# A change to a kernel

A Trainium2 kernel in Tile for eight cores. Each change is traced through the code before it is run; then its result is given, and at the end why.

## The inputs

From the reference program:

~~~python
D_MODEL = 2048
BATCH = 1
SEQ = 512
DEPTH = 2
N_MIXERS = 2
N_A_LAYERS = (DEPTH + 1) // 2
N_B_LAYERS = DEPTH // 2
EPS = 1e-6
EXPAND = 2
CHUNK = 128
A_WIDTH = EXPAND * D_MODEL
A_GROUPS = 16
A_GROUP_DIM = A_WIDTH // A_GROUPS
B_HEAD_DIM = 128
B_HEADS = D_MODEL // B_HEAD_DIM
B_WIDTH = B_HEADS * B_HEAD_DIM
Q_BLOCK = 128
FORGET_BIAS_MEAN = 3.0
kernel_name = "hybrid_gmlp_fox_interleaved"
_drawn_inputs = setup_float32
def setup_float32(seed: int = 0) -> dict:
    key = jax.random.key(0)
    ks = jax.random.split(key, 13)
    f32 = jnp.float32
    x = jax.random.normal(ks[0], (BATCH, SEQ, D_MODEL), f32)
    a_norm_g = 1.0 + 0.05 * jax.random.normal(ks[1], (N_A_LAYERS, D_MODEL), f32)
    a_w_in = jax.random.normal(ks[2], (N_A_LAYERS, D_MODEL, 3 * A_WIDTH), f32) * D_MODEL ** -0.5
    a_v_norm_g = 1.0 + 0.05 * jax.random.normal(ks[3], (N_A_LAYERS, A_WIDTH), f32)
    a_w_s = jax.random.normal(ks[4], (N_A_LAYERS, A_GROUPS, CHUNK, CHUNK), f32) * CHUNK ** -0.5
    a_b_s = 1.0 + 0.1 * jax.random.normal(ks[5], (N_A_LAYERS, A_GROUPS, CHUNK), f32)
    a_w_out = jax.random.normal(ks[6], (N_A_LAYERS, A_WIDTH, D_MODEL), f32) * A_WIDTH ** -0.5
    b_norm_g = 1.0 + 0.05 * jax.random.normal(ks[7], (N_B_LAYERS, D_MODEL), f32)
    b_w_in = jax.random.normal(ks[8], (N_B_LAYERS, D_MODEL, 4 * B_WIDTH + B_HEADS), f32) * D_MODEL ** -0.5
    b_f_bias = FORGET_BIAS_MEAN + 0.5 * jax.random.normal(ks[9], (N_B_LAYERS, B_HEADS), f32)
    b_q_norm_g = 1.0 + 0.05 * jax.random.normal(ks[10], (N_B_LAYERS, B_HEAD_DIM), f32)
    b_k_norm_g = 1.0 + 0.05 * jax.random.normal(ks[11], (N_B_LAYERS, B_HEAD_DIM), f32)
    b_w_out = jax.random.normal(ks[12], (N_B_LAYERS, B_WIDTH, D_MODEL), f32) * B_WIDTH ** -0.5
    return {"x": x, "a_norm_g": a_norm_g, "a_w_in": a_w_in, "a_v_norm_g": a_v_norm_g,
            "a_w_s": a_w_s, "a_b_s": a_b_s, "a_w_out": a_w_out,
            "b_norm_g": b_norm_g, "b_w_in": b_w_in, "b_f_bias": b_f_bias,
            "b_q_norm_g": b_q_norm_g, "b_k_norm_g": b_k_norm_g, "b_w_out": b_w_out}
def setup_float32(seed=0):
    import zlib
    import numpy as np
    out = dict(_drawn_inputs(seed))
    spreads = {}
    factors = {'a_v_norm_g': 4.413, 'b_norm_g': 3.763, 'b_q_norm_g': 7.548, 'b_k_norm_g': 8.0}
    for name, (base, spread) in spreads.items():
        noise = np.random.default_rng([zlib.crc32(name.encode()), seed]).standard_normal(out[name].shape)
        drawn = base * np.exp(spread * noise) if base else spread * noise
        out[name] = __import__('jax').numpy.asarray(drawn.astype(out[name].dtype))
    for name, factor in factors.items():
        out[name] = (out[name] * factor).astype(out[name].dtype)
    return out
def setup_inputs():
    return {k: jnp.asarray(v).astype(jnp.bfloat16) for k, v in setup_float32(0).items()}
~~~

## The kernel

This version passes the check below.

~~~python
from concourse import mybir
import concourse.bass as bass
AF = mybir.ActivationFunctionType
ALU = mybir.AluOpType
AX = mybir.AxisListType
I32 = mybir.dt.int32
F32, F16, BF = mybir.dt.float32, mybir.dt.float16, mybir.dt.bfloat16
ALL = [list(range(8))]
D, T, NC, EPS = 2048, 512, 4, 1e-6
def input_shard_spec():
    S = ("core_a", "core_b", "hbm")
    return {
        "a_v_norm_g": (None, S),
        "a_w_s": (None, S, None, None),
        "a_b_s": (None, S, None),
        "a_w_out": (None, None, S),
        "b_norm_g": (None, S),
        "b_f_bias": (None, S),
        "b_w_out": (None, None, S),
    }
def kernel(tc, ins, outs):
    nc = tc.nc
    out = outs[0]
    V, A, G, PE, SP = nc.vector, nc.scalar, nc.gpsimd, nc.tensor, nc.sync
    with (
        tc.sbuf_pool(name="cst", bufs=1) as cst,
        tc.sbuf_pool(name="wts", bufs=1) as wts,
        tc.sbuf_pool(name="act", bufs=1) as act,
        tc.sbuf_pool(name="tmp", bufs=2) as tmp,
        tc.sbuf_pool(name="ovv", bufs=1) as ovv,
        tc.sbuf_pool(name="ovz", bufs=1) as ovz,
        tc.sbuf_pool(name="ovu", bufs=1) as ovu,
        tc.sbuf_pool(name="ovh", bufs=1) as ovh,
        tc.sbuf_pool(name="ovx", bufs=1) as ovx,
        tc.psum_pool(name="ps", bufs=1) as ps,
    ):
        def psum(tag, shape, dt, bufs):
            return ps.tile(shape, dt, name=tag, tag=tag, bufs=bufs)
        def mm_t(n=512):
            return psum("mm", [128, n], F32, 3)
        def tp_t(n, dt):
            return psum("tp", [128, n, 128], dt, 2)
        xin = ins["x"][0].rearrange("(c p) d -> c p d", p=128)
        xc = [ovx.tile([128, D], BF, name=f"x{c}", offset=c * 4160) for c in range(2)]
        wA = {
            "v": ovv.tile([128, 16, 512], BF, name="w_v", offset=0),
            "z": ovz.tile([128, 16, 512], BF, name="w_z", offset=0),
            "u": ovu.tile([128, 16, 512], BF, name="w_u", offset=0),
        }
        off = {"u": 0, "v": 4096, "z": 8192}
        wain = ins["a_w_in"][0].rearrange("(k p) n -> p k n", p=128)
        wo = wts.tile([128, 32, 256], BF, name="wo")
        woin = ins["a_w_out"][0].rearrange("(k p) n -> p k n", p=128)
        wB = wts.tile([128, 16, 1026], BF, name="wB")
        wbin = ins["b_w_in"][0].rearrange("(k p) n -> p k n", p=128)
        xres = act.tile([128, NC, 256], BF, name="xres")
        def small(name, shape, src):
            t = cst.tile(shape, BF, name=name)
            SP.dma_start(out=t[:], in_=src)
            return t
        SP.dma_start(out=xc[0][:, 0:1024], in_=xin[0][:, 0:1024])
        g16 = small("g16", [16, 128], ins["a_norm_g"][0].rearrange("(k p) -> k p", p=128))
        SP.dma_start(out=xc[0][:, 1024:2048], in_=xin[0][:, 1024:2048])
        SP.dma_start(out=xc[1][:], in_=xin[1])
        pid = SP.partition_id()
        xrin = ins["x"][0].rearrange("(c p) d -> p c d", p=128)
        def load_wA(n, k0, k1):
            return SP.dma_start(out=wA[n][:, k0:k1, :], in_=wain[:, k0:k1, bass.ds(pid * 512 + off[n], 512)])
        def load_wB(i, k0, k1):
            return SP.dma_start(out=wB[:, k0:k1, i * 256:(i + 1) * 256],
                                in_=wbin[:, k0:k1, bass.ds(pid * 256 + i * 2048, 256)])
        load_wA("v", 0, 2)
        SP.dma_start(out=xres[:, 2:4, :], in_=xrin[:, 2:4, bass.ds(pid * 256, 256)])
        g2 = small("g2", [2, 128], ins["a_norm_g"][0].rearrange("(k p) -> k p", p=128)[bass.ds(pid * 2, 2), :])
        load_wA("v", 2, 4)
        load_wA("v", 4, 8)
        load_wA("v", 8, 12)
        load_wA("v", 12, 16)
        gv = small("gv", [128, 512], ins["a_v_norm_g"][0].partition_broadcast(128))
        ws = small("ws", [128, 2, 128], ins["a_w_s"][0].rearrange("g t s -> t g s"))
        bs2 = small("bs2", [2, 128], ins["a_b_s"][0])
        gq = small("gq", [128, 128], ins["b_q_norm_g"][0].partition_broadcast(128))
        gk = small("gk", [128, 128], ins["b_k_norm_g"][0].partition_broadcast(128))
        gB = small("gB", [128, 256], ins["b_norm_g"][0].partition_broadcast(128))
        fb = small("fb", [128, 2], ins["b_f_bias"][0].partition_broadcast(128))
        later = [lambda n=n, k=k: load_wA(n, k, k + 8) for n in "zu" for k in (0, 8)]
        later += [lambda: SP.dma_start(out=xres[:, 0:2, :], in_=xrin[:, 0:2, bass.ds(pid * 256, 256)])]
        for i in range(4):
            later.append(lambda i=i: SP.dma_start(out=wo[:, i * 8:(i + 1) * 8, :], in_=woin[:, i * 8:(i + 1) * 8, :]))
        later.append(lambda: SP.dma_start(out=wB[:, :, 1024:1026], in_=wbin[:, :, bass.ds(pid * 2 + 8192, 2)]))
        for i in (3, 0, 1, 2):
            for k in (0, 8):
                later.append(lambda i=i, k=k: load_wB(i, k, k + 8))
        dep = mybir.DependencyInfo(mybir.DependencyClass.Sync, mybir.DependencyReason.DATA)
        def pump(after):
            if later:
                tc.add_manual_dep(later.pop(0)().ins, after.ins.name, dep, reason="pace")
        onesb = cst.tile([128, 128], BF, name="onesb")
        V.memset(onesb[:], 1.0)
        onesf = cst.tile([128, 128], F32, name="onesf")
        V.memset(onesf[:], 1.0)
        wrm = cst.tile([128, 512], BF, name="wrm")
        V.memset(wrm[:], 0.0)
        idb = cst.tile([128, 128], BF, name="idb")
        G.affine_select(out=idb[:], in_=onesb[:], compare_op=ALU.is_equal, fill=0.0, base=0,
                        pattern=[[-1, 128]], channel_multiplier=1)
        dmy = cst.tile([128, 1], F32, name="dmy")
        A.activation(dmy[:], onesf[:, 0:1], AF.Gelu_apprx_tanh)
        idh = cst.tile([128, 128], F16, name="idh")
        triu = cst.tile([128, 128], F32, name="triu")
        G.affine_select(out=triu[:], in_=onesf[:], compare_op=ALU.is_ge, fill=0.0, base=0,
                        pattern=[[1, 128]], channel_multiplier=-1)
        zerob = cst.tile([128, 128], BF, name="zerob")
        V.memset(zerob[:], 0.0)
        mneg = cst.tile([128, 128], BF, name="mneg")
        G.affine_select(out=mneg[:], in_=zerob[:], compare_op=ALU.is_ge, fill=-1e30, base=0,
                        pattern=[[-1, 128]], channel_multiplier=1)
        nhalf = cst.tile([128, 4], F32, name="nhalf")
        V.memset(nhalf[:], -0.5)
        selc = cst.tile([128, 2], F32, name="selc")
        sel = [cst.tile([128, 128], BF, name=f"sel{h}") for h in range(2)]
        parts = cst.tile([128, NC, 128], BF, name="parts")
        G.memset(parts[:], 0.0)
        def rsqrt(dst, src, n):
            G.tensor_tensor(dst, src, nhalf[:, 0:n], ALU.pow)
        def rsqrt_v(dst, src, n):
            y = tmp.tile([128, 4], F32, name="rs_y")
            a = tmp.tile([128, 4], F32, name="rs_a")
            y, a = y[:, 0:n], a[:, 0:n]
            V.tensor_scalar(a.bitcast(I32), src.bitcast(I32), 1, None, ALU.logical_shift_right)
            V.tensor_scalar(y.bitcast(I32), a.bitcast(I32), -1.0, float(0x5F3759DF), ALU.mult, ALU.add)
            for it in range(2):
                o = dst if it == 1 else y
                V.scalar_tensor_tensor(a, y, -0.5, y, ALU.mult, ALU.mult)
                V.tensor_tensor(a, a, src, ALU.mult)
                V.scalar_tensor_tensor(o, a, 1.5, y, ALU.add, ALU.mult)
        def rsqrt256(dst, src):
            y = tmp.tile([128, 1], F32, name="rc_y")
            a = tmp.tile([128, 1], F32, name="rc_a")
            V.tensor_scalar(a[:].bitcast(I32), src.bitcast(I32), 1, None, ALU.logical_shift_right)
            V.tensor_scalar(y[:].bitcast(I32), a[:].bitcast(I32), -1.0, float(0x5F3759DF), ALU.mult, ALU.add)
            V.scalar_tensor_tensor(a[:], y[:], src, y[:], ALU.mult, ALU.mult)
            V.scalar_tensor_tensor(y[:], a[:], -3.0, y[:], ALU.add, ALU.mult)
            V.scalar_tensor_tensor(a[:], y[:], src, y[:], ALU.mult, ALU.mult)
            V.scalar_tensor_tensor(dst, a[:], -12.0, y[:], ALU.add, ALU.mult)
        with tc.manual_schedule(engines={mybir.EngineType.PE, mybir.EngineType.SP}):
            wps = mm_t()
            for _ in range(5):
                PE.matmul(wps[:], wrm[:, 0:128], wrm[:], start=True, stop=True)
            gp = psum("sm", [128, 16], BF, 1)
            PE.transpose(gp[:], g16[:], idb[0:16, 0:16])
            gA = cst.tile([128, 16], F32, name="gA")
            V.tensor_copy(gA[:], gp[:])
            hT = ovh.tile([128, 16, 256], F16, name="hT", offset=0)
            hx = ovh.tile([128, 8, 258], F32, name="hx", offset=8192)
            hs = act.tile([128, 258], F32, name="hs")
            g2p = psum("s", [128, 2], BF, 2)
            gO = cst.tile([128, 2], F32, name="gO")
            def hk(c, k):
                if c < 2:
                    return hT[:, k, c * 128:(c + 1) * 128]
                r, j = divmod(k, 2)
                return hx[:, r, j * 128 + (c - 2) * 64:j * 128 + (c - 1) * 64].bitcast(F16)
            rstd = act.tile([128, NC], F32, name="rstd")
            hr = act.tile([128, NC], F32, name="hr")
            ssx = act.tile([128, NC], F32, name="ssx")
            evac = {}
            order = mybir.DependencyInfo(mybir.DependencyClass.NoSync, mybir.DependencyReason.DATA)
            def after_evac(ins):
                tc.add_manual_dep(ins.ins, evac["last"].ins.name, order, reason="order")
            def XT(c, j):
                t = tp_t(8, BF)
                for k in range(8):
                    PE.transpose(t[:, k, :], xc[c][:, (j * 8 + k) * 128:(j * 8 + k + 1) * 128], idb[:])
                evac["last"] = V.tensor_tensor(hT[:, j * 8:(j + 1) * 8, c * 128:(c + 1) * 128], t[:],
                                               gA[:, j * 8:(j + 1) * 8].unsqueeze(2).to_broadcast([128, 8, 128]),
                                               ALU.mult)
            def XS(c):
                sq = tmp.tile([128, D], BF, name="junk", tag="junk", bufs=1)
                A.activation(sq[:], xc[c][:], AF.Square, accum_out=ssx[:, c:c + 1])
                ms = tmp.tile([128, 1], F32, name="msx")
                after_evac(V.tensor_scalar(ms[:], ssx[:, c:c + 1], 1.0 / D, EPS, ALU.mult, ALU.add))
                rsqrt(rstd[:, c:c + 1], ms[:], 1)
                V.tensor_scalar(hr[:, c:c + 1], rstd[:, c:c + 1], 0.5, None, ALU.mult)
            def consts():
                after_evac(V.tensor_copy(idh[:], idb[:]))
                for h in range(2):
                    after_evac(V.tensor_reduce(selc[:, h:h + 1], idb[:, 0:6].rearrange("p (a b) -> p b a", b=2)[:, h],
                                               AX.X, ALU.add))
                    V.tensor_scalar(sel[h][:], onesf[:], selc[:, h:h + 1], None, ALU.mult)
            def mmA(n, *cs, mid=None, pace=()):
                p = [mm_t() for _ in cs]
                for k in range(16):
                    if mid and k in mid:
                        mid[k]()
                    for i, c in enumerate(cs):
                        m = PE.matmul(p[i][:], hk(c, k), wA[n][:, k, :],
                                      start=(k == 0), stop=(k == 15))
                    if k in pace:
                        pump(m)
                return p
            v16 = act.tile([128, NC, 512], F16, name="v16")
            ssv = act.tile([128, NC], F32, name="ssv")
            def Vst(c, p):
                vg = tmp.tile([128, 512], F32, name="vg", tag="ga", bufs=3)
                A.activation(vg[:], p[:], AF.Gelu_apprx_tanh, scale=rstd[:, c:c + 1])
                sq = tmp.tile([128, 512], BF, name="junk", tag="junk", bufs=1)
                A.activation(sq[:], vg[:], AF.Square, accum_out=ssv[:, c:c + 1])
                V.tensor_tensor(v16[:, c, :], vg[:], gv[:], ALU.mult)
            def bcast(dst, src, pat, stream):
                with tc.collective(replica_groups=ALL, shared_outs=[dst], sems=1, stream=stream) as cc:
                    (recv,) = cc.sems
                    inc = cc.remote_dma_broadcast_einops(dst, src, remote_sem=recv, repeat=pat)
                    cc.wait_inc(recv, inc, acquire=[dst])
            def XO():
                PE.transpose(g2p[:], g2[:], idb[0:2, 0:2])
                t = psum("s", [128, 2, 2, 128], BF, 2)
                for j in range(2):
                    for c in range(2):
                        PE.transpose(t[:, j, c, :], xres[:, c + 2, j * 128:(j + 1) * 128], idb[:])
                after_evac(V.tensor_copy(gO[:], g2p[:]))
                for j in range(2):
                    evac["last"] = V.tensor_scalar(hs[:, j * 128:(j + 1) * 128].bitcast(F16), t[:, j].rearrange("p c t -> p (c t)"),
                                    gO[:, j:j + 1], None, ALU.mult)
                for c in range(2):
                    sq = tmp.tile([128, 256], BF, name="junk", tag="junk", bufs=1)
                    A.activation(sq[:], xres[:, c + 2, :], AF.Square, accum_out=hs[:, 256 + c:257 + c])
                bcast(hx[:], hs[:], "R p f -> S p R f", "h")
            def XS2():
                ms = tmp.tile([128, 2], F32, name="msx2")
                V.tensor_reduce(ms[:], hx[:, :, 256:258].rearrange("p r o -> p o r"), AX.X, ALU.add)
                V.tensor_scalar(ms[:], ms[:], 1.0 / D, EPS, ALU.mult, ALU.add)
                rsqrt(rstd[:, 2:4], ms[:], 2)
                V.tensor_scalar(hr[:, 2:4], rstd[:, 2:4], 0.5, None, ALU.mult)
            XT(0, 0)
            for _ in range(2):
                PE.matmul(wps[:], wrm[:, 0:128], wrm[:], start=True, stop=True)
            XT(0, 1)
            p0, p1 = mm_t(), mm_t()
            def v_mm(p, c, *ks):
                for k in ks:
                    m = PE.matmul(p[:], hk(c, k), wA["v"][:, k, :], start=(k == 0), stop=(k == 15))
                return m
            XT(1, 0)
            v_mm(p0, 0, 0, 1)
            XT(1, 1)
            v_mm(p0, 0, 2, 3)
            XO()
            v_mm(p1, 1, 0, 1, 2, 3)
            XS(0)
            XS(1)
            consts()
            v_mm(p0, 0, 4, 5, 6, 7)
            for k in range(8, 16):
                v_mm(p1, 1, k - 4)
                m = v_mm(p0, 0, k)
                if k in (9, 12, 15):
                    pump(m)
            v_mm(p1, 1, 12, 13, 14, 15)
            XS2()
            Vst(0, p0)
            Vst(1, p1)
            Vst(2, mmA("v", 2, pace=(4, 12))[0])
            Vst(3, mmA("v", 3, pace=(3, 11))[0])
            wp = tp_t(2, BF)
            for g in range(2):
                PE.transpose(wp[:, g, :], ws[:, g, :], idb[:])
            wT = cst.tile([128, 2, 128], F16, name="wT")
            V.tensor_tensor(wT[:], wp[:], triu[:].unsqueeze(1).to_broadcast([128, 2, 128]), ALU.mult)
            bp = psum("sm", [128, 2], BF, 1)
            PE.transpose(bp[:], bs2[:], idb[0:2, 0:2])
            bcol = cst.tile([128, 2], F32, name="bcol")
            V.tensor_copy(bcol[:], bp[:])
            ssvall = act.tile([128, 8, NC], F32, name="ssvall")
            bcast(ssvall[:], ssv[:], "R p f -> S p R f", "v")
            sv = act.tile([128, NC], F32, name="sv")
            V.tensor_reduce(sv[:], ssvall[:].rearrange("p r c -> p c r"), AX.X, ALU.add)
            V.tensor_scalar(sv[:], sv[:], 1.0 / 4096, EPS, ALU.mult, ALU.add)
            rv = act.tile([128, NC], F32, name="rv")
            rsqrt_v(rv[:], sv[:], NC)
            wS = act.tile([128, NC, 256], F16, name="wS")
            for c in range(NC):
                V.tensor_scalar(wS[:, c, :], wT[:].rearrange("p a b -> p (a b)"), rv[:, c:c + 1], None, ALU.mult)
            zz = {}
            uz = {}
            yA = {}
            yall = {}
            def Zst(c):
                p = mmA("z", c, pace=(3, 11))[0]
                th = tmp.tile([128, 512], F32, name="th", tag="ga", bufs=3)
                A.activation(th[:], p[:], AF.Tanh, scale=hr[:, c:c + 1])
                zz[c] = tmp.tile([128, 512], F32, name="zz", bufs=4)
                V.scalar_tensor_tensor(zz[c][:], th[:], 1.0, p[:], ALU.add, ALU.mult)
            def Ust(c, mid=None):
                p = mmA("u", c, mid=mid, pace=(3, 11))[0]
                ug = tmp.tile([128, 512], F32, name="ug", tag="ga", bufs=3)
                A.activation(ug[:], p[:], AF.Gelu_apprx_tanh, scale=rstd[:, c:c + 1])
                uz[c] = tmp.tile([128, 512], F32, name="uz")
                V.scalar_tensor_tensor(uz[c][:], zz[c][:], hr[:, c:c + 1], ug[:], ALU.mult, ALU.mult)
            def Mst(c):
                p = mm_t()
                for g in range(2):
                    PE.matmul(p[:, g * 256:(g + 1) * 256], wS[:, c, g * 128:(g + 1) * 128],
                              v16[:, c, g * 256:(g + 1) * 256], start=True, stop=True)
                yA[c] = tmp.tile([128, 512], F16, name="yA")
                for g in range(2):
                    s = slice(g * 256, (g + 1) * 256)
                    V.scalar_tensor_tensor(yA[c][:, s], p[:, s], bcol[:, g:g + 1], uz[c][:, s], ALU.add, ALU.mult)
            def Tst(c):
                t = tp_t(4, F16)
                for j in range(4):
                    PE.transpose(t[:, j, :], yA[c][:, j * 128:(j + 1) * 128], idh[:])
                yT = tmp.tile([128, 4, 128], F16, name="yT")
                V.tensor_copy(yT[:], t[:])
                yall[c] = (ovz if c > 1 else ovv).tile([128, 8, 512], F16, name=f"yall{c}", offset=(c % 2) * 8192)
                bcast(yall[c][:], yT[:].rearrange("p a b -> p (a b)"), "R p f -> S p R f", f"y{c}")
            x1 = act.tile([128, NC, 256], F32, name="x1")
            x1p = {}
            x1g = {}
            xs = {}
            xall = {}
            po = {}
            def Omm(c, k0, k1):
                if k0 == 0:
                    po[c] = mm_t(256)
                p = po[c]
                for k in range(k0, k1):
                    r, j = divmod(k, 4)
                    PE.matmul(p[:], yall[c][:, r, j * 128:(j + 1) * 128], wo[:, k, :], start=(k == 0), stop=(k == 31))
            def Ost(c, k0=0):
                Omm(c, k0, 32)
                p = po[c]
                V.tensor_tensor(x1[:, c, :], p[:], xres[:, c, :], ALU.add)
                x1g[c] = tmp.tile([128, 256], F16, name="x1g")
                V.tensor_tensor(x1g[c][:], x1[:, c, :], gB[:], ALU.mult)
                xs[c] = tmp.tile([128, 130], F32, name="xs")
                V.memset(xs[c][:, 129:130], 0.0)
                sq = tmp.tile([128, 256], BF, name="junk", tag="junk", bufs=1)
                A.activation(sq[:], x1[:, c, :], AF.Square, accum_out=xs[c][:, 128:129])
            def OTst(c):
                t = tp_t(2, F16)
                for j in range(2):
                    PE.transpose(t[:, j, :], x1g[c][:, j * 128:(j + 1) * 128], idh[:])
                V.tensor_copy(xs[c][:, 0:128].bitcast(F16), t[:].rearrange("p a b -> p (a b)"))
                xall[c] = ovx.tile([128, 8, 130], F32, name=f"xall{c}", offset=c * 4160)
                bcast(xall[c][:], xs[c][:], "R p f -> S p R f", f"x{c}")
            pf = act.tile([128, NC, 2], F32, name="pf")
            hr1 = act.tile([128, NC], F32, name="hr1")
            eps1 = act.tile([128, NC], F32, name="eps1")
            crow = act.tile([128, T], BF, name="crow")
            kT = act.tile([128, 2, T], F16, name="kT")
            qT = {}
            vB = act.tile([128, NC, 256], F16, name="vB")
            zT = {}
            qk16 = {}
            z16 = {}
            logf = {}
            def xk(c, k):
                r, j = divmod(k, 2)
                return xall[c][:, r, j * 64:(j + 1) * 64].bitcast(F16)
            def mmB(c, lo, n, mid):
                p = mm_t(n)
                for k in range(16):
                    if mid and k in mid:
                        for fn in mid[k]:
                            fn()
                    PE.matmul(p[:], xk(c, k), wB[:, k, lo:lo + n], start=(k == 0), stop=(k == 15))
                return p
            def Fall():
                f = act.tile([128, NC, 2], F32, name="f")
                V.tensor_tensor(f[:], pf[:], hr1[:].unsqueeze(2).to_broadcast([128, NC, 2]), ALU.mult)
                V.scalar_tensor_tensor(f[:], f[:], 2.0, fb[:].unsqueeze(1).to_broadcast([128, NC, 2]), ALU.mult, ALU.add)
                na = act.tile([128, NC, 2], F32, name="na")
                V.scalar_tensor_tensor(na[:], f[:], -1.0, f[:], ALU.mult, ALU.min)
                e = act.tile([128, NC, 2], F32, name="e")
                A.activation(e[:], na[:], AF.Exp)
                l = act.tile([128, NC, 2], F32, name="l")
                V.tensor_scalar(l[:], e[:], -0.30685282, 1.0, ALU.mult, ALU.add)
                V.tensor_tensor(l[:], l[:], e[:], ALU.mult)
                w = act.tile([128, NC, 2], F32, name="lw")
                a = act.tile([128, NC, 2], F32, name="la")
                b = act.tile([128, NC, 2], F32, name="lb")
                V.tensor_scalar(w[:], e[:], 1.0, None, ALU.add)
                for _ in range(2):
                    A.activation(b[:], l[:], AF.Exp)
                    V.tensor_tensor(a[:], w[:], b[:], ALU.add)
                    V.tensor_tensor(b[:], w[:], b[:], ALU.subtract)
                    V.reciprocal(a[:], a[:])
                    V.scalar_tensor_tensor(b[:], b[:], 2.0, a[:], ALU.mult, ALU.mult)
                    V.tensor_tensor(l[:], l[:], b[:], ALU.add)
                logf = act.tile([128, NC, 2], F32, name="logf")
                V.scalar_tensor_tensor(logf[:], f[:], 0.0, l[:], ALU.min, ALU.subtract)
                pre = act.tile([128, NC, 2], F32, name="pre")
                V.memset(pre[:, 0, :], 0.0)
                for c in range(1, NC):
                    V.tensor_tensor(pre[:, c, :], pre[:, c - 1, :], logf[:, c - 1, :], ALU.add)
                return logf, pre
            def Call(logf, pre):
                p = psum("sm", [128, NC, 2], F32, 1)
                PE.matmul(p[:], triu[:], logf[:], start=True, stop=False)
                PE.matmul(p[:], onesf[:], pre[:], start=False, stop=True)
                nr = act.tile([128, NC, 2], F32, name="nr")
                V.tensor_scalar(nr[:], p[:], -1.0, None, ALU.mult)
                for i in range(3):
                    V.tensor_copy(parts[:, :, 2 * i:2 * i + 2], nr[:])
                    if i < 2:
                        V.tensor_tensor(nr[:], nr[:], parts[:, :, 2 * i:2 * i + 2], ALU.subtract)
            def CTall():
                t = tp_t(4, BF)
                for c in range(NC):
                    PE.transpose(t[:, c, :], parts[:, c, :], idb[:])
                V.tensor_copy(crow[:], t[:].rearrange("p a b -> p (a b)"))
            gqk = cst.tile([128, 128], F32, name="gqk")
            V.scalar_tensor_tensor(gqk[:], gq[:], float(128 ** -0.5), gk[:], ALU.mult, ALU.mult)
            def QKst(c, mid=None):
                p = mmB(c, 0, 512, mid)
                ssq = tmp.tile([128, 4], F32, name="ssq")
                for i in range(4):
                    sq = tmp.tile([128, 128], BF, name="junk", tag="junk", bufs=1)
                    A.activation(sq[:], p[:, i * 128:(i + 1) * 128], AF.Square, accum_out=ssq[:, i:i + 1])
                m = tmp.tile([128, 4], F32, name="mq")
                V.tensor_scalar(m[:], ssq[:], 1.0 / 128, eps1[:, c:c + 1], ALU.mult, ALU.add)
                rq = tmp.tile([128, 4], F32, name="rq")
                rsqrt(rq[:], m[:], 4)
                qk16[c] = tmp.tile([128, 512], F16, name="qk16")
                for i in range(4):
                    s = slice(i * 128, (i + 1) * 128)
                    if i < 2:
                        V.scalar_tensor_tensor(qk16[c][:, s], p[:, s], rq[:, i:i + 1], gqk[:], ALU.mult, ALU.mult)
                    else:
                        A.activation(qk16[c][:, s], p[:, s], AF.Copy, scale=rq[:, i:i + 1])
            def QTst(c):
                t = tp_t(4, F16)
                for j in range(4):
                    PE.transpose(t[:, j, :], qk16[c][:, j * 128:(j + 1) * 128], idh[:])
                qT[c] = act.tile([128, 2, 128], F16, name=f"qT{c}")
                V.tensor_copy(kT[:, :, c * 128:(c + 1) * 128], t[:, 2:4, :])
                V.tensor_copy(qT[c][:], t[:, 0:2, :])
            def ZBst(c, mid=None):
                ms = tmp.tile([128, 1], F32, name="ms1")
                V.tensor_reduce(ms[:], xall[c][:, :, 128:129].rearrange("p r o -> p o r"), AX.X, ALU.add)
                V.tensor_scalar(ms[:], ms[:], 1024.0 / D, 1024.0 * EPS, ALU.mult, ALU.add)
                V.tensor_scalar(eps1[:, c:c + 1], ms[:], EPS / 1024.0, None, ALU.mult)
                rsqrt256(hr1[:, c:c + 1], ms[:])
                p = mmB(c, 768, 258, mid)
                th = tmp.tile([128, 256], F32, name="thb", tag="ga", bufs=3)
                A.activation(th[:], p[:, 0:256], AF.Tanh, scale=hr1[:, c:c + 1])
                V.tensor_copy(pf[:, c, :], p[:, 256:258])
                zf = tmp.tile([128, 256], F32, name="zf", tag="uz")
                V.scalar_tensor_tensor(zf[:], th[:], 1.0, p[:, 0:256], ALU.add, ALU.mult)
                z16[c] = tmp.tile([128, 256], F16, name="z16", bufs=4)
                V.tensor_scalar(z16[c][:], zf[:], hr1[:, c:c + 1], 2.0, ALU.mult, ALU.mult)
            def ZTst(c):
                t = tp_t(2, F16)
                for j in range(2):
                    PE.transpose(t[:, j, :], z16[c][:, j * 128:(j + 1) * 128], idh[:])
                zT[c] = act.tile([128, 256], F16, name=f"zT{c}")
                V.tensor_copy(zT[c][:], t[:].rearrange("p a b -> p (a b)"))
            def VBst(c, mid=None):
                p = mmB(c, 512, 256, mid)
                A.activation(vB[:, c, :], p[:], AF.Copy, scale=hr1[:, c:c + 1])
            P16 = {}
            dg = {}
            PT = {}
            def Sst(c, h):
                n = (c + 1) * 128
                p = psum("s", [128, 512], F32, 2)
                PE.matmul(p[:, 0:n], qT[c][:, h, :], kT[:, h, 0:n], start=True, stop=False)
                PE.matmul(p[:, 0:n], sel[h][:], crow[:, 0:n], start=False, stop=False)
                PE.matmul(p[:, n - 128:n], idb[:], mneg[:], start=False, stop=True)
                nm = tmp.tile([128, 1], F32, name="nm")
                V.tensor_reduce(nm[:], p[:, 0:n], AX.X, ALU.max, negate=True)
                P16[c, h] = tmp.tile([128, 512], F16, name="P16", tag="zz", bufs=4)
                sm = tmp.tile([128, 1], F32, name="sm")
                A.activation(P16[c, h][:, 0:n], p[:, 0:n], AF.Exp, bias=nm[:], accum_out=sm[:])
                ri = tmp.tile([128, 1], F32, name="ri")
                V.reciprocal(ri[:], sm[:])
                dg[c, h] = tmp.tile([128, 128], F16, name="dg", bufs=4)
                V.tensor_scalar(dg[c, h][:], idh[:], ri[:], None, ALU.mult)
            def PTst(c, h):
                n = (c + 1) * 128
                t = psum("tp", [128, 512], F32, 2)
                for b in range(c + 1):
                    PE.matmul(t[:, b * 128:(b + 1) * 128], P16[c, h][:, b * 128:(b + 1) * 128], dg[c, h][:],
                              start=True, stop=True)
                PT[c, h] = act.tile([128, n], F16, name=f"PT{c}{h}")
                if h:
                    V.tensor_copy(PT[c, h][:], t[:, 0:n])
                else:
                    A.activation(PT[c, h][:], t[:, 0:n], AF.Copy)
            yball = {}
            def PVst(c):
                p = psum("sm", [128, 256], F32, 1)
                for h in range(2):
                    for b in range(c + 1):
                        PE.matmul(p[:, h * 128:(h + 1) * 128], vB[:, b, h * 128:(h + 1) * 128],
                                  PT[c, h][:, b * 128:(b + 1) * 128], start=(b == 0), stop=(b == c))
                yb = tmp.tile([128, 256], F16, name="yb")
                V.tensor_tensor(yb[:], p[:], zT[c][:], ALU.mult)
                yball[c] = ovh.tile([128, 8, 256], F16, name=f"yball{c}", offset=c * 4096)
                bcast(yball[c][:], yb[:], "R p f -> S p R f", f"b{c}")
            pb = {}
            def Bmm(c, k0, k1):
                if k0 == 0:
                    pb[c] = mm_t(256)
                p = pb[c]
                for k in range(k0, k1):
                    r, j = divmod(k, 2)
                    PE.matmul(p[:], yball[c][:, r, j * 128:(j + 1) * 128], wbo[:, k, :], start=(k == 0), stop=(k == 15))
            def Bout(c):
                o = tmp.tile([128, 256], BF, name="o")
                V.tensor_tensor(o[:], pb[c][:], x1[:, c, :], ALU.add)
                oall = ovz.tile([128, 8, 256], BF, name=f"oall{c}", offset=c * 4096)
                bcast(oall[:], o[:], "R p f -> S p R f", f"o{c}")
                SP.dma_start(out=out[0].rearrange("(c p) d -> c p d", p=128)[c], in_=oall[:].rearrange("p r f -> p (r f)"))
            def Bst(c):
                Bmm(c, 0, 16)
                Bout(c)
            for c in range(NC):
                Zst(c)
            Ust(0)
            for c in range(1, NC):
                Ust(c, mid={7: lambda: Mst(c - 1), 14: lambda: Tst(c - 1)})
            while later:
                later.pop(0)()
            wbo = ovu.tile([128, 16, 256], BF, name="wbo", offset=0)
            wboin = ins["b_w_out"][0].rearrange("(k p) n -> p k n", p=128)
            for k in (0, 8):
                SP.dma_start(out=wbo[:, k:k + 8, :], in_=wboin[:, k:k + 8, :])
            Omm(0, 0, 12)
            Mst(3)
            Omm(0, 12, 22)
            Tst(3)
            Ost(0, 22)
            Omm(1, 0, 16)
            OTst(0)
            Ost(1, 16)
            Omm(2, 0, 16)
            OTst(1)
            Ost(2, 16)
            Omm(3, 0, 16)
            OTst(2)
            Ost(3, 16)
            L = lambda fn, *a: (lambda: fn(*a))
            ZBst(0, {12: [L(OTst, 3)]})
            ZBst(1)
            ZBst(2, {6: [L(ZTst, 0)]})
            ZBst(3, {6: [L(ZTst, 1)]})
            fc = Fall()
            QKst(0, {12: [L(ZTst, 2)]})
            QKst(1, {2: [L(ZTst, 3)], 15: [L(QTst, 0)]})
            VBst(0, {2: [L(Call, *fc)]})
            VBst(1, {2: [L(CTall)], 9: [L(Sst, 0, 0)], 11: [L(Sst, 0, 1)], 13: [L(QTst, 1)]})
            QKst(2, {3: [L(Sst, 1, 0)], 5: [L(Sst, 1, 1)], 7: [L(PTst, 0, 0)], 8: [L(PTst, 0, 1)],
                     14: [L(PVst, 0)]})
            QKst(3, {0: [L(PTst, 1, 0)], 1: [L(PTst, 1, 1)], 7: [L(PVst, 1)], 13: [L(QTst, 2)]})
            VBst(2, {2: [L(Sst, 2, 0)], 4: [L(Sst, 2, 1)]})
            Bmm(0, 0, 8)
            PTst(2, 0)
            Bmm(0, 8, 11)
            PTst(2, 1)
            Bmm(0, 11, 16)
            Bout(0)
            QTst(3)
            VBst(3, {4: [L(Sst, 3, 0)], 6: [L(Sst, 3, 1)], 8: [L(PVst, 2)]})
            Bmm(1, 0, 4)
            PTst(3, 0)
            Bmm(1, 4, 8)
            PTst(3, 1)
            Bmm(1, 8, 12)
            PVst(3)
            Bmm(1, 12, 16)
            Bout(1)
            Bst(2)
            Bst(3)
~~~

## The check

Each version is built for the chip and then run in the instruction-level simulator with its race detector on. The run must end, and the outputs must be finite and agree with the reference within bounds. A version can fail by a data race, a semaphore race, a deadlock, NaN or inf, wrong values, a read of memory that it has not written, or a refusal by the build. The simulator fills memory that was never written with NaN and refuses most reads of bytes that still belong to an earlier tile. Tile gives a tile its slot at its first write; tiles of one tag take their slots in the order in which the code first writes them, while other ready work may be reordered; a deadlock over slots is found when the kernel is built.

## Change 1, to the kernel above

~~~diff
--- before.py
+++ after.py
@@ -1,5 +1,6 @@
 from concourse import mybir
 import concourse.bass as bass
+from concourse.replica_groups import get_dma_mask_from_physical, logical_to_physical_core_id
 AF = mybir.ActivationFunctionType
 ALU = mybir.AluOpType
 AX = mybir.AxisListType
@@ -507,12 +508,33 @@
                 for k in range(k0, k1):
                     r, j = divmod(k, 2)
                     PE.matmul(p[:], yball[c][:, r, j * 128:(j + 1) * 128], wbo[:, k, :], start=(k == 0), stop=(k == 15))
+            o = {}
+            oall = {}
+            outv = out[0].rearrange("(c p) d -> c p d", p=128)
             def Bout(c):
-                o = tmp.tile([128, 256], BF, name="o")
-                V.tensor_tensor(o[:], pb[c][:], x1[:, c, :], ALU.add)
-                oall = ovz.tile([128, 8, 256], BF, name=f"oall{c}", offset=c * 4096)
-                bcast(oall[:], o[:], "R p f -> S p R f", f"o{c}")
-                SP.dma_start(out=out[0].rearrange("(c p) d -> c p d", p=128)[c], in_=oall[:].rearrange("p r f -> p (r f)"))
+                o[c] = tmp.tile([128, 256], BF, name="o", bufs=4)
+                V.tensor_tensor(o[c][:], pb[c][:], x1[:, c, :], ALU.add)
+                oall[c] = ovz.tile([128, 8, 256], BF, name=f"oall{c}", offset=c * 4096)
+                if c == 0:
+                    bcast(oall[c][:], o[c][:], "R p f -> S p R f", "o0")
+                    store(c)
+            def store(c):
+                SP.dma_start(out=outv[c], in_=oall[c][:].rearrange("p r f -> p (r f)"))
+            def gather(cs):
+                with tc.collective(replica_groups=ALL, shared_outs=[oall[c][:] for c in cs], sems=len(cs),
+                                   stream="og") as cc:
+                    for arm in tc.SwitchCoreId([mybir.EngineType.Pool], n=128):
+                        rank = arm.logical % 8
+                        root = logical_to_physical_core_id(arm.logical - rank, arm.node_id_4)
+                        masks = [get_dma_mask_from_physical(
+                            logical_to_physical_core_id(arm.logical - rank + r, arm.node_id_4), root)
+                            for r in range(8)]
+                        for i, c in enumerate(cs):
+                            cc.remote_dma(oall[c][:, rank, :], o[c][:], remote_sem=cc.sems[i], pid=root % 8,
+                                          routing_id=arm.pa.rid, dma_engine_mask=masks[rank])
+                        if rank == 0:
+                            for i, c in enumerate(cs):
+                                cc.wait_inc(cc.sems[i], sum(m.bit_count() for m in masks), acquire=[oall[c][:]])
             def Bst(c):
                 Bmm(c, 0, 16)
                 Bout(c)
@@ -548,8 +570,8 @@
             ZBst(3, {6: [L(ZTst, 1)]})
             fc = Fall()
             QKst(0, {12: [L(ZTst, 2)]})
-            QKst(1, {2: [L(ZTst, 3)], 15: [L(QTst, 0)]})
-            VBst(0, {2: [L(Call, *fc)]})
+            QKst(1, {2: [L(ZTst, 3)]})
+            VBst(0, {2: [L(Call, *fc)], 8: [L(QTst, 0)]})
             VBst(1, {2: [L(CTall)], 9: [L(Sst, 0, 0)], 11: [L(Sst, 0, 1)], 13: [L(QTst, 1)]})
             QKst(2, {3: [L(Sst, 1, 0)], 5: [L(Sst, 1, 1)], 7: [L(PTst, 0, 0)], 8: [L(PTst, 0, 1)],
                      14: [L(PVst, 0)]})
@@ -573,3 +595,6 @@
             Bout(1)
             Bst(2)
             Bst(3)
+            gather([1, 2, 3])
+            for c in range(1, NC):
+                store(c)
~~~

### Trace

1. Hunks in order.
- Import: adds `get_dma_mask_from_physical` and `logical_to_physical_core_id`.
- `Bout`: `o` and `oall` become dicts. Tag `o` goes from 2 to 4 buffers. Only `c == 0` still uses `bcast` and stores at once.
- New `store(c)`: an SP DMA from `oall[c]` to `outv[c]`.
- New `gather(cs)`: one collective on stream `og` with three semaphores, remote DMAs per Pool arm, and a wait under `if rank == 0`.
- `QTst(0)` moves from `QKst(1)` at k=15 to `VBst(0)` at k=8.
- Tail: `gather([1, 2, 3])`, then `store(1)`, `store(2)`, `store(3)` on every core.

2. Does the `QTst` move break slots or an operand? `qk16` has 2 buffers. `QKst(0)` takes one and `QKst(1)` the other. `QTst(0)` now reads the first during `VBst(0)`, and `QTst(1)` reads the second in `VBst(1)` at k=13. The third `qk16` is written in `QKst(2)`, after both. PE order is fixed by `manual_schedule`, so `QTst(0)` precedes `QKst(2)`.

The first reader of `qT[0]` and `kT[:, :, 0:128]` is `Sst(0, 0)` in `VBst(1)` at k=9, which is later. The tag `tp` has 2 slots: `ZTst(3)` in `QKst(1)`, `QTst(0)` in `VBst(0)`, then `CTall` at k=2 of `VBst(1)`. Each is evacuated by a VectorE copy that needs no later PE work. `Call` uses tag `sm`, which is separate. The move is closed by `VBst(0, {2: [L(Call, *fc)], 8: [L(QTst, 0)]})` standing before the `VBst(1, ...)` line.

3. Does the larger `o` tag fit? The growth is 2 × 512 B = 1,024 B per partition. The pools, rounded to 32 B:
- `cst` 9,472
- `wts` 16,384 + 32,832 = 49,216
- `act` 28,416
- `tmp` 37,760 with the four `o` buffers
- overlays 3 × 16,384 + 16,448 + 16,640 = 82,240

The total is 207,104 B. The Trainium skill (SBUF page) gives about 208 KiB usable, or 212,992 B. About 5.8 KB remain, so space is not the failure.

4. Are the four `o` tiles safe until the gather reads them? `o[0]` to `o[3]` take four distinct slots, and nothing else uses tag `o`. `o[c]` is written by `V.tensor_tensor(o[c][:], pb[c][:], x1[:, c, :], ALU.add)`. The remote DMA reads `o[1]`, `o[2]`, `o[3]` under the dict names that `Bout` filled. `Bst(2)` and `Bst(3)` both run before `gather`. Each `pb` is consumed in its own `Bout`, so the three `mm` banks rotate as before.

5. What does `gather` send? Take logical core 3: rank = 3, `arm.logical - rank` = 0, and `root` is the physical id of logical core 0. It issues three DMAs, i = 0, 1, 2, into `oall[1][:, 3, :]`, `oall[2][:, 3, :]` and `oall[3][:, 3, :]` with `pid=root % 8`. Core 7 fills row 7 and core 0 fills row 0 of its own tile. The eight destination slices are disjoint, each [128, 256] bf16, matching `o[c]`. Every one of them goes to the root, and `pid` never takes another value.

6. Is the semaphore count right on the root? For each c, eight senders raise `cc.sems[i]`, and the wait is for `sum(m.bit_count() for m in masks)` over all eight masks. If a sender adds one per engine in its mask, the sum is the full total and no partial subset can reach it. Each chunk has its own semaphore, so chunk 2 cannot fill chunk 1's count. The Trainium skill (DMA page) says that only the full count means that all data landed, and the full total is what is awaited. What `remote_dma` adds per engine is not printed.

7. Are the root's stores ordered and its bytes free? The wait carries `acquire=[oall[c][:]]`, and `store(c)` reads `oall[c]` afterwards. `oall[1]` lies at `ovz` bytes 4096 to 8191, inside `yall2` (0 to 8191). `oall[2]` and `oall[3]` cover `yall3` (8192 to 16383). The last readers of `yall2` and `yall3` are `Omm(2, ...)` and `Ost(3, 16)`, long before. The tiles are listed in `shared_outs`, which is where the collective learns of the slots. On rank 0 the path is consistent.

8. What do ranks 1 to 7 read in their stores? The tail runs `store(c)` for c = 1, 2, 3 with no rank test: `SP.dma_start(out=outv[c], in_=oall[c][:]...)`. On core 1 the only lines that name `oall[1]` are its allocation, its listing in `shared_outs`, remote DMAs whose destination is the root, and the store. The wait with `acquire` is inside `if rank == 0`, so core 1 neither acquires the tile nor receives a byte of it.

The earlier code had `bcast` writing all eight rows on every core and each core acquiring `dst`. That delivery is gone for chunks 1 to 3, while the reader on each core stays.

9. What are those bytes on core 1? `ovz` offset 4096 was last written as `yall2`, rows 4 to 7, by the stage-A broadcast. It was therefore written memory, but under another tile. The check refuses most reads of bytes that still belong to an earlier tile. `store(1)` on core 1 reads 4,096 B per partition of exactly that kind. `store(2)` and `store(3)` read `yall3` bytes in the same way.

Could the listing in `shared_outs` transfer ownership locally without a write? The printed code gives the transfer a separate argument, `acquire=`, and only rank 0 executes it. If the read were let through, cores 1 to 7 would put fp16 stage-A values into their `out` rows 128 to 511. That is harmless only if the outputs of those cores are not compared, and no printed line says which cores are compared.

10. Remaining places. `store(0)` keeps its broadcast on all cores. A hang looks unlikely: the Pool arms of ranks 1 to 7 hold no `cc.wait_inc`, rank 0's wait is fed by all eight senders, and the SP stores for chunks 1 to 3 are last in SP order. GpSimd touches no PSUM here. The destination partition is dim 0 throughout.

11. Weighing. The `QTst` move, the space and the root's count close. The open fault is certain on every schedule for seven of eight cores: `store(1)` reads an `oall[1]` that no write reached and no `acquire` covered, over bytes of `yall2`. That read comes before any comparison of values, so a refused stale read is the first failure expected. The doubt is whether the simulator treats `shared_outs` as taking over the bytes and whether only core 0's output counts; if both hold, the version would pass.

Verdict before the run: it reads memory that it has not written, or goes out of bounds (chance of passing: 36 in 100).

### Result

The version read memory that it had not written, or went out of bounds.

~~~text
concourse.bass_interp.WorkerFailure: Worker process crashed during simulation: 2 (exit code 1), 3 (exit code 1), 4 (exit code 1), 5 (exit code 1), 6 (exit code 1), 7 (exit code 1), 8 (exit code 1)
Worker 2 raised RuntimeError: Attempt to read data for sbuf tensor oall1_1593 (id: 256) accessed memory that's potentially conflicting with
- yall2_653 (line 316, id: 100)
(The other workers' errors are in this exception's `raised`, and on stderr.)
~~~

## Trying a fix

Steps 8 and 9 found this fault: the message's `oall1_1593` is `oall[1]`, read by `store(1)`, and `yall2_653` is the earlier tile on its `ovz` bytes. Workers 2 to 8 are the non-root ranks. The repair confines the last three stores to the root.

~~~diff
--- before.py
+++ after.py
@@ -597,4 +597,6 @@
             Bst(3)
             gather([1, 2, 3])
-            for c in range(1, NC):
-                store(c)
+            for arm in tc.SwitchCoreId([mybir.EngineType.Pool], n=128):
+                if arm.logical % 8 == 0:
+                    for c in range(1, NC):
+                        G.dma_start(out=outv[c], in_=oall[c][:].rearrange("p r f -> p (r f)"))
~~~

Only the rank that receives all rows now reads `oall[1]` to `oall[3]`, and its reads still follow the join and wait for each full count. No tile is added. The risks are local DMAs inside Pool arms, arms that stay empty, and a check that compares rows 128 to 511 of every core's output. The printed Pool switch built, which favours the same construct here. Chance of passing: 62 in 100.

The patched version passed the check.

The run confirms that, with the last three stores confined to rank 0, no stale `oall` bytes are read; it was not run on a chip. The patch cures the fault and keeps the gather. It gives up the SP queue for these stores, which Pool now issues inside a second switch, and the other ranks' own stores of rows 128 to 511. The passing run does not show who reads those rows. `store(0)` needs no mending, since chunk 0 is still broadcast.

## Why change 1 failed

The deciding rule comes from the check: it refuses most reads of bytes that still belong to an earlier tile. Ordering is not the fault, since a count announced in one arm is padded in the others at the join; the data simply never arrives. Before the change, `bcast` wrote all eight rows of each `oall` tile on every core, so every core's store read its own delivered rows.

On a chip (not run) the seven cores would store stale fp16 values into those rows. Whether anyone reads them, or whether `out` is shared, is not printed.

The trace in hindsight. The forecast before the first run was right, and steps 8 and 9 decided it. The recount agrees for the space total (207,104 B) and the overlay offsets.

Step 9 is false in "only rank 0 executes it": `cc.wait_inc` executes nothing by default. It declares a count and makes later reads and writes of the `acquire` buffers wait, and it transfers no ownership. Steps 8 and 11 are false in that no `acquire` covers the store on core 1: that store stands after the join, so it waits there too for the padded count, although no data comes with it.

The result settles one open doubt: listing a tile in `shared_outs` does not make its local bytes readable. The patched version's pass suggests that the check does not need rows 128 to 511 from the other cores' own stores. Step 6 rested on the unprinted increment of `remote_dma`, and step 9 rightly left open which cores' outputs are compared.

To carry over. When a broadcast to all cores becomes a gather to one root, check that every later read of the gathered tile, the final stores included, takes only bytes that were written or delivered on the core that reads. A read of all the gathered rows, as here, belongs on the root.
